# A change to a kernel

A Trainium2 kernel in Tile for eight cores. Each change is traced through the code before it is run; then its result is given, and at the end why.

## The inputs

From the reference program:

~~~python
D_MODEL = 1024
BATCH = 1
SEQ = 256
DEPTH = 2
CHUNK = 64
LRU_WIDTH = D_MODEL // 2
LRU_BLOCKS = 8
LRU_BLOCK_DIM = LRU_WIDTH // LRU_BLOCKS
CONV_WIDTH = 4
LRU_C = 8.0
SB_HEADS = 8
SB_HEAD_DIM = (D_MODEL - LRU_WIDTH) // SB_HEADS
SB_WIDTH = SB_HEADS * SB_HEAD_DIM
MIX_WIDTH = LRU_WIDTH + SB_WIDTH
IN_WIDTH = 2 * LRU_WIDTH + 3 * SB_WIDTH
Q_BLOCK = 128
D_FF = 3 * D_MODEL
N_EXPERTS = 8
TOP_K = 2
EXPERT_BLOCK = 256
N_DENSE = (DEPTH + 1) // 2
N_MOE = DEPTH // 2
NORM_EPS = 1e-6
kernel_name = 'hymba_rglru_stickbreaking_moe_trunk'
_drawn_inputs = setup_float32
def setup_float32(seed: int = 0) -> dict:
    key = jax.random.key(0)
    ks = jax.random.split(key, 24)
    f32 = jnp.float32
    nrm = lambda k, shp, sc: jax.random.normal(k, shp, f32) * sc
    a0 = jax.random.uniform(ks[9], (DEPTH, LRU_WIDTH), f32, 0.9, 0.999)
    sig = a0 ** (1.0 / LRU_C)
    lru_lambda = jnp.log(sig) - jnp.log1p(-sig)
    return {
        'x': nrm(ks[0], (BATCH, SEQ, D_MODEL), 1.0),
        'mix_norm': 1.0 + nrm(ks[1], (DEPTH, D_MODEL), 0.01),
        'w_in': nrm(ks[2], (DEPTH, D_MODEL, IN_WIDTH), D_MODEL ** -0.5),
        'conv_w': nrm(ks[3], (DEPTH, CONV_WIDTH, LRU_WIDTH), CONV_WIDTH ** -0.5),
        'conv_b': nrm(ks[4], (DEPTH, LRU_WIDTH), 0.01),
        'w_rgate': nrm(ks[5], (DEPTH, LRU_BLOCKS, LRU_BLOCK_DIM, LRU_BLOCK_DIM), LRU_BLOCK_DIM ** -0.5),
        'b_rgate': nrm(ks[6], (DEPTH, LRU_BLOCKS, LRU_BLOCK_DIM), 0.01),
        'w_igate': nrm(ks[7], (DEPTH, LRU_BLOCKS, LRU_BLOCK_DIM, LRU_BLOCK_DIM), LRU_BLOCK_DIM ** -0.5),
        'b_igate': nrm(ks[8], (DEPTH, LRU_BLOCKS, LRU_BLOCK_DIM), 0.01),
        'lru_lambda': lru_lambda,
        'lru_out_norm': 1.0 + nrm(ks[10], (DEPTH, LRU_WIDTH), 0.01),
        'sb_out_norm': 1.0 + nrm(ks[11], (DEPTH, SB_WIDTH), 0.01),
        'w_out': nrm(ks[12], (DEPTH, MIX_WIDTH, D_MODEL), MIX_WIDTH ** -0.5),
        'ffn_norm': 1.0 + nrm(ks[13], (DEPTH, D_MODEL), 0.01),
        'dense_w_gate': nrm(ks[14], (N_DENSE, D_MODEL, D_FF), D_MODEL ** -0.5),
        'dense_w_up': nrm(ks[15], (N_DENSE, D_MODEL, D_FF), D_MODEL ** -0.5),
        'dense_w_down': nrm(ks[16], (N_DENSE, D_FF, D_MODEL), D_FF ** -0.5),
        'router_w': nrm(ks[17], (N_MOE, D_MODEL, N_EXPERTS), D_MODEL ** -0.5),
        'moe_w_gate': nrm(ks[18], (N_MOE, N_EXPERTS, D_MODEL, D_FF), D_MODEL ** -0.5),
        'moe_w_up': nrm(ks[19], (N_MOE, N_EXPERTS, D_MODEL, D_FF), D_MODEL ** -0.5),
        'moe_w_down': nrm(ks[20], (N_MOE, N_EXPERTS, D_FF, D_MODEL), D_FF ** -0.5),
        'final_norm': 1.0 + nrm(ks[21], (D_MODEL,), 0.01),
    }
def setup_float32(seed=0):
    import zlib
    import numpy as np
    out = dict(_drawn_inputs(seed))
    spreads = {}
    factors = {'mix_norm': 3.086,
     'b_rgate': 8.0,
     'b_igate': 8.0,
     'lru_out_norm': 6.894,
     'sb_out_norm': 7.732,
     'ffn_norm': 4.482,
     'final_norm': 5.49}
    for name, (base, spread) in spreads.items():
        noise = np.random.default_rng([zlib.crc32(name.encode()), seed]).standard_normal(out[name].shape)
        drawn = base * np.exp(spread * noise) if base else spread * noise
        out[name] = __import__('jax').numpy.asarray(drawn.astype(out[name].dtype))
    for name, factor in factors.items():
        out[name] = (out[name] * factor).astype(out[name].dtype)
    return out
def setup_inputs():
    return {k: jnp.asarray(v).astype(jnp.bfloat16) for k, v in setup_float32(0).items()}
~~~

## The kernel

This version passes the check below.

~~~python
import ml_dtypes
import numpy as np
import concourse.bass as bass
from concourse import mybir
BF = mybir.dt.bfloat16
F16 = mybir.dt.float16
F32 = mybir.dt.float32
I16 = mybir.dt.int16
ACT = mybir.ActivationFunctionType
OP = mybir.AluOpType
AX = mybir.AxisListType
GROUPS = [list(range(8))]
EPS = 1e-6
NEG = -30720.0
NLE = "natural_log_exp_and_others"
SILU = "silu_and_others"
def input_shard_spec():
    e = ("core_a", "core_b", "hbm")
    return {
        "conv_w": (None, None, e),
        "conv_b": (None, e),
        "w_rgate": (None, e, None, None),
        "b_rgate": (None, e, None),
        "w_igate": (None, e, None, None),
        "b_igate": (None, e, None),
        "lru_lambda": (None, e),
        "lru_out_norm": (None, e),
        "sb_out_norm": (None, e),
        "w_out": (None, None, e),
        "ffn_norm": (None, e),
        "dense_w_gate": (None, None, e),
        "dense_w_up": (None, None, e),
        "dense_w_down": (None, e, None),
        "router_w": (None, e, None),
        "moe_w_gate": (None, e, None, None),
        "moe_w_up": (None, e, None, None),
        "moe_w_down": (None, e, None, None),
        "final_norm": (e,),
    }
def kernel(tc, ins, outs):
    nc = tc.nc
    V, S, G, T = nc.vector, nc.scalar, nc.gpsimd, nc.tensor
    dep = mybir.DependencyInfo(mybir.DependencyClass.Sync, mybir.DependencyReason.DATA)
    def after(d, ev):
        if ev is not None:
            tc.add_manual_dep(d.ins, ev.ins.name, dep, reason="prefetch window")
        return d
    ctx = []
    def pool(fn, **kw):
        c = fn(**kw)
        ctx.append(c)
        return c.__enter__()
    W = pool(tc.sbuf_pool, name="weights", bufs=1)
    OV = pool(tc.sbuf_pool, name="early", bufs=1)
    C = pool(tc.sbuf_pool, name="work", bufs=1)
    mcm = tc.sbuf_pool(name="mix", bufs=1)
    M = mcm.__enter__()
    ov_at = [0]
    def early(shape, dt, name):
        n = int(np.prod(shape[1:])) * 2
        t = OV.tile(shape, dt, name=name, offset=ov_at[0])
        ov_at[0] += n
        return t
    PS = pool(tc.psum_pool, name="psB", bufs=7)
    def bank(dt=F32):
        if dt == F32:
            return PS.tile([128, 512], F32, name="bank")
        return PS.tile([128, 1024], dt, name="bank")
    pid_sp = nc.sync.partition_id()
    pid_v = nc.vector.partition_id()
    pid_g = nc.gpsimd.partition_id()
    wps = PS.tile([128, 512], F32, name="warm_ps", bufs=1)
    def warmup(n):
        for _ in range(n):
            T.matmul(wps[:], lhsT=warm[:, 0:128], rhs=warm[:], start=True, stop=True)
    ms = tc.manual_schedule(engines={mybir.EngineType.PE, mybir.EngineType.Activation, mybir.EngineType.DVE})
    ms.__enter__()
    warm = W.tile([128, 512], BF, name="warm")
    V.memset(warm[:], 0.0)
    prm = W.tile([19, 128], BF, name="prm")
    V.memset(prm[:], 0.0)
    x_nat = early([128, 2, 1024], BF, "x_nat")
    xv = ins["x"][0].rearrange("(t p) d -> p t d", p=128)
    for t in range(2):
        nc.sync.dma_start(out=x_nat[:, t], in_=xv[:, t])
    ident_b = W.tile([128, 128], BF, name="ident_b")
    c_id = nc.inline_tensor(np.eye(128).astype(ml_dtypes.bfloat16), name="c_id")
    nc.scalar.dma_start(out=ident_b[:], in_=c_id[:, :])
    mrow = W.tile([16, 128], BF, name="mrow")
    nc.scalar.dma_start(out=mrow[:], in_=ins["mix_norm"].rearrange("l (k p) -> (l k) p", p=128))
    ar = np.arange(128)
    tri_np = np.where(ar[:, None] >= ar[None, :], -8.0, 0.0)
    ut_np = (ar[:, None] < ar[None, :]) * 1.0
    c_all = nc.inline_tensor(np.concatenate([tri_np, ut_np, np.eye(128), np.broadcast_to(np.arange(1.0, 257.0), (128, 256))], 1).astype(np.float16), name="c_all")
    call = W.tile([128, 640], F16, name="call")
    nc.scalar.dma_start(out=call[:], in_=c_all[:, :])
    S.preload_act_table_set(NLE)
    w_in = []
    for L in range(2):
        w_in.append(early([128, 8, 5, 64], BF, f"w_in{L}"))
    def load_w_in(L, ev=None):
        src = ins["w_in"][L].rearrange("(k p) (g c) -> g p k c", p=128, g=5)
        for g in (0, 1, 2, 3, 4):
            after(nc.sync.dma_start(out=w_in[L][:, :, g, :], in_=src[g][:, :, bass.ds(pid_sp * 64, 64)]), ev)
    load_w_in(0)
    A = nc.gpsimd.dma_start
    wri = W.tile([64, 2, 128], BF, name="wri")
    A(out=prm[0:8, 0:64], in_=ins["conv_w"].rearrange("l j c -> (l j) c"))
    A(out=prm[8:10, 0:64], in_=ins["conv_b"][:, :])
    A(out=prm[10:12, 0:64], in_=ins["b_rgate"][:, 0])
    A(out=prm[10:12, 64:128], in_=ins["b_igate"][:, 0])
    A(out=prm[12:14, 0:64], in_=ins["lru_lambda"][:, :])
    A(out=prm[14:16, 0:64], in_=ins["lru_out_norm"][:, :])
    A(out=prm[14:16, 64:128], in_=ins["sb_out_norm"][:, :])
    A(out=prm[16:18, :], in_=ins["ffn_norm"][:, :])
    A(out=prm[18:19, :], in_=ins["mix_norm"][1:2, bass.ds(pid_g * 128, 128)])
    A(out=wri[:, :, 0:64], in_=ins["w_rgate"][:, 0].rearrange("l i j -> i l j"))
    small_loads = A(out=wri[:, :, 64:128], in_=ins["w_igate"][:, 0].rearrange("l i j -> i l j"))
    ut = call[:, 128:256]
    ident_h = call[:, 256:384]
    iota = call[:, 384:640]
    wr = W.tile([128, 8], BF, name="wr")
    A(out=wr[:], in_=ins["router_w"][0])
    gbc = W.tile([128, 2, 128], BF, name="gbc")
    A(out=gbc[:, 0], in_=ins["ffn_norm"][1].partition_broadcast(128))
    A(out=gbc[:, 1], in_=ins["final_norm"][:].partition_broadcast(128))
    tri = W.tile([128, 2, 128], F32, name="tri")
    G.memset(tri[:, 1], -8.0)
    ones_h = W.tile([128, 128], F16, name="ones_h")
    G.memset(ones_h[:], 1.0)
    ident_f = W.tile([128, 128], F32, name="ident_f")
    mneg = W.tile([128, 128], BF, name="mneg")
    w_out = []
    for L in range(2):
        w_out.append(early([128, 8, 128], BF, f"w_out{L}"))
    def load_w_out(L, ev=None):
        for h in range(2):
            after(nc.sync.dma_start(out=w_out[L][64 * h:64 * h + 64], in_=ins["w_out"][L][512 * h:512 * h + 512].rearrange("(r p) c -> p r c", p=64)), ev)
    load_w_out(0, small_loads)
    dwg = early([128, 8, 384], BF, "dwg")
    dwu = early([128, 8, 384], BF, "dwu")
    dwd = early([128, 3, 1024], BF, "dwd")
    after(nc.sync.dma_start(out=dwg[:], in_=ins["dense_w_gate"][0].rearrange("(k p) f -> p k f", p=128)), small_loads)
    after(nc.sync.dma_start(out=dwu[:], in_=ins["dense_w_up"][0].rearrange("(k p) f -> p k f", p=128)), small_loads)
    after(nc.sync.dma_start(out=dwd[:], in_=ins["dense_w_down"][0].rearrange("(k p) f -> p k f", p=128)), small_loads)
    wg = W.tile([128, 8, 3072], BF, name="wg")
    wu = W.tile([128, 8, 3072], BF, name="wu")
    gv = ins["moe_w_gate"][0, 0].rearrange("(k p) f -> p k f", p=128)
    uv = ins["moe_w_up"][0, 0].rearrange("(k p) f -> p k f", p=128)
    dv = ins["moe_w_down"][0, 0].rearrange("(k p) f -> p k f", p=128)
    pieces = []
    for i in range(8):
        sl = slice(384 * i, 384 * i + 384)
        pieces.append((wg[:, :, sl], gv[:, :, sl]))
        pieces.append((wu[:, :, sl], uv[:, :, sl]))
    for i in range(8):
        sl = slice(3 * i, 3 * i + 3)
        pieces.append((i, dv[:, sl]))
    wd = [None] * 8
    pieces.reverse()
    def prefetch(n, ev):
        for _ in range(n):
            if pieces:
                o, i = pieces.pop()
                if isinstance(o, int):
                    wd[o] = OV.tile([128, 3, 1024], BF, name=f"wd{o}", offset=6144 * o)
                    o = wd[o][:]
                after(nc.sync.dma_start(out=o, in_=i), ev)
    mcol = W.tile([128, 16], F32, name="mcol")
    warmup(6)
    pt0 = bank(BF)
    T.transpose(pt0[:, 0:16], mrow[:], ident_b[0:16, 0:16])
    V.tensor_copy(mcol[:], pt0[:, 0:16])
    G.tensor_copy(tri[:, 0], call[:, 0:128])
    G.tensor_scalar(out=mneg[:], in0=call[:, 0:128], scalar1=-NEG / 8.0, scalar2=None, op0=OP.mult)
    P = W.tile([128, 19], F32, name="P")
    def params():
        pt = bank(BF)
        T.transpose(pt[:, 0:19], prm[:], ident_b[0:19, 0:19])
        V.tensor_copy(P[:], pt[:, 0:19])
        G.tensor_scalar(out=spl[:], in0=P[0:64, 12:14], scalar1=-1.0, scalar2=30.0, op0=OP.mult, op1=OP.min)
    def params2():
        S.activation(spe[:], spl[:], ACT.Exp)
        S.activation(spe[:], spe[:], ACT.Ln, bias=1.0)
        G.tensor_scalar(out=spl[:], in0=P[0:64, 12:14], scalar1=-1.0, scalar2=None, op0=OP.mult)
        V.tensor_tensor(out=spl[:], in0=spl[:], in1=spe[:], op=OP.max)
        G.tensor_scalar(out=la1[:], in0=spl[:], scalar1=-8.0, scalar2=None, op0=OP.mult)
        G.tensor_scalar(out=la2[:], in0=spl[:], scalar1=-16.0, scalar2=None, op0=OP.mult)
    wrif = W.tile([64, 2, 128], F32, name="wrif")
    G.tensor_copy(wrif[:], wri[:])
    wrf = W.tile([128, 8], F32, name="wrf")
    G.tensor_copy(wrf[:], wr[:])
    blk = W.tile([128, 2], BF, name="blk")
    G.memset(blk[:], 0.0)
    G.memset(blk[0:64, 0:1], 1.0)
    G.memset(blk[64:128, 1:2], 1.0)
    epsb = W.tile([128, 1], F32, name="epsb")
    G.memset(epsb[:], EPS)
    one_eps = W.tile([128, 1], F32, name="one_eps")
    G.memset(one_eps[:], 1.0 + 2.0 ** -23)
    spl = W.tile([64, 2], F32, name="spl")
    spe = W.tile([64, 2], F32, name="spe")
    la1 = W.tile([64, 2], F32, name="la1")
    la2 = W.tile([64, 2], F32, name="la2")
    def rsqrt_nat(ss, n, scale, nm):
        r = C.tile([128, n], F32, name="r" + nm)
        S.activation(r[:], ss, ACT.Ln, bias=epsb[:], scale=scale)
        S.activation(r[:], r[:], ACT.Exp, scale=-0.5)
        return r
    mhalf = W.tile([128, 2], F32, name="mhalf")
    G.memset(mhalf[:], -0.5)
    def rsqrt_pool(ss, scale):
        r = C.tile([128, 2], F32, name="rpool")
        G.tensor_scalar(out=r[:], in0=ss, scalar1=scale, scalar2=EPS, op0=OP.mult, op1=OP.add)
        G.tensor_tensor(out=r[:], in0=r[:], in1=mhalf[:], op=OP.pow)
        return r
    def bcast_rows(r, nm):
        ps = bank()
        for t in range(2):
            T.matmul(ps[:, 128 * t:128 * t + 128], lhsT=r[:, t:t + 1].to_broadcast([128, 128]), rhs=ident_f[:], start=True, stop=True)
        o = C.tile([128, 256], F32, name="bc" + nm)
        S.copy(o[:], ps[:, 0:256])
        return o
    def gather(mine, F, nm):
        ev = C.tile([128, 8, F], I16, name="ev" + nm)
        with tc.collective(replica_groups=GROUPS, shared_outs=[ev[:]], sems=1) as cc:
            (rs,) = cc.sems
            inc = cc.remote_dma_broadcast_einops(ev[:], mine[:], remote_sem=rs, repeat="R p f -> S p R f")
            cc.wait_inc(rs, inc, acquire=[ev[:]])
        return ev[:, :, 0:256].bitcast(F16), ev[:, :, 256:F].bitcast(F32)
    def exchange(send, nm):
        ev = C.tile([128, 8, 256], F16, name="ex" + nm)
        with tc.collective(replica_groups=GROUPS, shared_outs=[ev[:]], sems=1) as cc:
            (rs,) = cc.sems
            inc = cc.remote_dma_broadcast_einops(ev[:], send[:], remote_sem=rs, rearrange="R p S f -> S p R f")
            cc.wait_inc(rs, inc, acquire=[ev[:]])
        return ev
    def f32view(t, n):
        return t.bitcast(F32)
    xs = W.tile([128, 2, 128], F32, name="xs")
    def in_proj_k(L, k, ps2, h, lo_):
        w = w_in[L]
        T.matmul(ps2[0][:, 0:256], lhsT=w[:, k, 0:2, :], rhs=h, start=(k == 0), stop=(k == 7))
        T.matmul(ps2[1][:, 0:256], lhsT=w[:, k, 2:4, :], rhs=h, start=(k == 0), stop=(k == 7 and lo_ is None))
        if lo_ is not None:
            T.matmul(ps2[1][:, 0:256], lhsT=w[:, k, 2:4, :], rhs=lo_, start=False, stop=(k == 7))
    def mixer(L, ps2, hp, rn, rbc_f):
        psa, psq = ps2
        w = w_in[L]
        rbc = rbc_f()
        psv = bank()
        for t in range(2):
            for k in range(8):
                T.matmul(psv[:, 64 * t:64 * t + 64], lhsT=hp(k)[:, 128 * t:128 * t + 128], rhs=w[:, k, 4, :], start=(k == 0), stop=(k == 7))
        gr_ = M.tile([64, 256], F32, name="graw")
        S.copy(gr_[:], psa[64:128, 0:256])
        v = M.tile([128, 2, 64], F32, name="v")
        for t in range(2):
            S.activation(v[:, t], psv[:, 64 * t:64 * t + 64], ACT.Copy, scale=rn[:, t:t + 1])
        xp = M.tile([64, 260], F32, name="xp")
        V.memset(xp[:, 0:4], 0.0)
        qk = M.tile([64, 2, 256], F32, name="qk")
        V.tensor_tensor(out=qk[:, 0], in0=psq[0:64, 0:256], in1=rbc[0:64], op=OP.mult)
        V.tensor_tensor(out=qk[:, 1], in0=psq[64:128, 0:256], in1=rbc[64:128], op=OP.mult)
        V.tensor_tensor(out=xp[:, 4:260], in0=psa[0:64, 0:256], in1=rbc[0:64], op=OP.mult)
        if L == 0:
            params()
        gt = M.tile([64, 256], F32, name="gt")
        gi = M.tile([64, 256], F32, name="gi")
        gs = M.tile([64, 256], F32, name="gs")
        k2 = 2.0 * 0.7978845608028654
        G.tensor_tensor(out=gt[:], in0=gr_[:], in1=rbc[0:64], op=OP.mult)
        G.tensor_tensor(out=gi[:], in0=gt[:], in1=gt[:], op=OP.mult)
        G.tensor_scalar(out=gi[:], in0=gi[:], scalar1=0.044715 * k2, scalar2=k2, op0=OP.mult, op1=OP.add)
        G.tensor_tensor(out=gi[:], in0=gi[:], in1=gt[:], op=OP.mult)
        G.tensor_scalar(out=gi[:], in0=gi[:], scalar1=-40.0, scalar2=None, op0=OP.max)
        def scores(ps, last):
            T.matmul(ps[:, 0:256], lhsT=qk[:, 1, 0:128], rhs=qk[:, 0, :], start=True, stop=False)
            T.matmul(ps[:, 256:384], lhsT=qk[:, 1, 128:256], rhs=qk[:, 0, 128:256], start=False, stop=False)
            T.matmul(ps[:, 0:128], lhsT=ident_b[:], rhs=mneg[:], start=False, stop=False)
            T.matmul(ps[:, 256:384], lhsT=ident_b[:], rhs=mneg[:], start=False, stop=last)
        warmup(2)
        z = bank()
        scores(z, True)
        z2 = bank()
        scores(z2, False)
        warmup(1)
        xc = M.tile([64, 256], F32, name="xc")
        zc = M.tile([128, 384], F32, name="zc")
        sp = M.tile([128, 384], F32, name="sp")
        ri = M.tile([128, 256], F32, name="ri")
        def tap(j):
            V.scalar_tensor_tensor(out=xc[:], in0=xp[:, 1 + j:257 + j], scalar=P[0:64, 4 * L + j:4 * L + j + 1], in1=xc[:], op0=OP.mult, op1=OP.add)
        V.tensor_scalar(out=xc[:], in0=xp[:, 1:257], scalar1=P[0:64, 4 * L:4 * L + 1], scalar2=P[0:64, 8 + L:9 + L], op0=OP.mult, op1=OP.add)
        tap(1)
        V.tensor_scalar(out=zc[:], in0=z[:, 0:384], scalar1=240.0, scalar2=None, op0=OP.min)
        S.activation(zc[:], zc[:], ACT.Exp, scale=0.125)
        S.activation(zc[:], zc[:], ACT.Ln, bias=1.0)
        tap(2)
        tap(3)
        if L == 0:
            params2()
        psr = bank()
        T.matmul(psr[:, 0:256], lhsT=wrif[:, L, :], rhs=xc[:], start=True, stop=True)
        V.scalar_tensor_tensor(out=sp[:], in0=z[:, 0:384], scalar=0.125, in1=zc[:], op0=OP.mult, op1=OP.max)
        V.tensor_scalar(out=ri[:], in0=psr[:, 0:256], scalar1=P[:, 10 + L:11 + L], scalar2=-40.0, op0=OP.add, op1=OP.max)
        T.matmul(z2[:, 128:256], lhsT=tri[:, 1], rhs=sp[:, 256:384], start=False, stop=False)
        T.matmul(z2[:, 0:384], lhsT=tri[:, 0], rhs=sp[:], start=False, stop=True)
        warmup(2)
        r_ = M.tile([64, 256], F32, name="r_")
        i_ = M.tile([64, 256], F32, name="i_")
        a = M.tile([64, 256], F32, name="a")
        a2 = M.tile([64, 256], F32, name="a2")
        wt = M.tile([128, 384], F32, name="wt")
        S.activation(gi[:], gi[:], ACT.Exp, scale=-1.0)
        S.activation(ri[:], ri[:], ACT.Exp, scale=-1.0)
        S.activation(gi[:], gi[:], ACT.Ln, bias=1.0)
        S.activation(ri[:], ri[:], ACT.Ln, bias=1.0)
        S.activation(gi[:], gi[:], ACT.Exp, scale=-1.0)
        S.activation(r_[:], ri[0:64], ACT.Exp, scale=-1.0)
        S.activation(a2[:], r_[:], ACT.Exp, scale=la2[:, L:L + 1])
        S.activation(i_[:], ri[64:128], ACT.Exp, scale=-1.0)
        S.activation(a2[:], a2[:], ACT.Ln, scale=-1.0, bias=one_eps[0:64])
        S.activation(wt[:], z2[:, 0:384], ACT.Exp, scale=0.125)
        S.activation(a2[:], a2[:], ACT.Exp, scale=0.5)
        S.activation(a[:], r_[:], ACT.Exp, scale=la1[:, L:L + 1])
        ya = bank()
        T.matmul(ya[0:64, 0:256], lhsT=v[:, 0], rhs=wt[:, 0:256], start=True, stop=False)
        T.matmul(ya[0:64, 128:256], lhsT=v[:, 1], rhs=wt[:, 256:384], start=False, stop=True)
        warmup(3)
        G.tensor_tensor(out=gs[:], in0=gi[:], in1=gt[:], op=OP.mult)
        u = M.tile([64, 256], F32, name="u")
        G.tensor_tensor(out=u[:], in0=i_[:], in1=xc[:], op=OP.mult)
        V.tensor_tensor(out=u[:], in0=u[:], in1=a2[:], op=OP.mult)
        hs = M.tile([64, 256], F32, name="hs")
        V.tensor_tensor_scan(out=hs[:], data0=a[:], data1=u[:], initial=0.0, op0=OP.mult, op1=OP.add)
        pay = C.tile([128, 264], I16, name="pay")
        yl = M.tile([64, 256], F32, name="yl")
        sq = M.tile([128, 256], BF, name="sq")
        py = pay[:, 0:256].bitcast(F16)
        S.activation(sq[64:128], ya[0:64, 0:256], ACT.Square)
        S.activation(py[64:128], ya[0:64, 0:256], ACT.Copy, scale=P[64:128, 14 + L:15 + L])
        V.tensor_tensor(out=yl[:], in0=hs[:], in1=gs[:], op=OP.mult)
        S.activation(sq[0:64], yl[:], ACT.Square)
        V.tensor_scalar(out=py[0:64], in0=yl[:], scalar1=P[0:64, 14 + L:15 + L], scalar2=None, op0=OP.mult)
        pss = bank()
        for t in range(2):
            T.matmul(pss[:, 2 * t:2 * t + 2], lhsT=sq[:, 128 * t:128 * t + 128], rhs=blk[:], start=True, stop=True)
        V.tensor_copy(pay[:, 256:264].bitcast(F32), pss[:, 0:4])
        warmup(8)
        return pay
    def out_proj(L, ev, evs):
        ss = C.tile([128, 4], F32, name="ss4")
        first = V.tensor_reduce(out=ss[:], in_=evs.rearrange("p r s -> p s r"), axis=AX.X, op=OP.add)
        r = rsqrt_nat(ss[:], 4, 1.0 / 512, "y")
        if L == 0:
            S.preload_act_table_set(SILU)
        o = [bank(), bank()]
        for t in range(2):
            for hh in range(2):
                for R in range(8):
                    T.matmul(o[hh][:, 128 * t:128 * t + 128], lhsT=ev[64 * hh:64 * hh + 64, R, 128 * t:128 * t + 128], rhs=w_out[L][64 * hh:64 * hh + 64, R, :], start=(R == 0), stop=(R == 7))
        for t in range(2):
            for hh in range(2):
                V.scalar_tensor_tensor(out=xs[:, t], in0=o[hh][:, 128 * t:128 * t + 128], scalar=r[:, 2 * t + hh:2 * t + hh + 1], in1=xs[:, t], op0=OP.mult, op1=OP.add)
        return first
    junk = C.tile([128, 1024], BF, name="junk")
    def sumsq(out2, src):
        for t in range(2):
            S.activation(junk[:, 0:src.shape[-1]], src[:, t], ACT.Square, accum_out=out2[:, t:t + 1])
    def slice_T(scale_col, out):
        ps = bank()
        for t in range(2):
            T.transpose(ps[:, 128 * t:128 * t + 128], xs[:, t], ident_f[:])
        V.tensor_scalar(out=out, in0=ps[:, 0:256], scalar1=scale_col, scalar2=None, op0=OP.mult)
    def send_x(scale_col, nm):
        pay = C.tile([128, 260], I16, name="payx")
        ss = C.tile([128, 2], F32, name="ssx")
        sumsq(ss, xs)
        slice_T(scale_col, pay[:, 0:256].bitcast(F16))
        V.tensor_copy(pay[:, 256:260].bitcast(F32), ss[:])
        warmup(9)
        return gather(pay, 260, nm)
    def recv_stats(evs):
        ss = C.tile([128, 2], F32, name="ssr")
        first = V.tensor_reduce(out=ss[:], in_=evs.rearrange("p r s -> p s r"), axis=AX.X, op=OP.add)
        return first, ss
    def add_exchanged(exv, scale):
        ps = bank()
        for R in range(8):
            i = T.matmul(ps[:, 0:256], lhsT=ident_h, rhs=exv[:, R, :], start=(R == 0), stop=(R == 7))
            if R == 0:
                first = i
        if scale is None:
            V.tensor_tensor(out=xs[:], in0=ps[:, 0:256].rearrange("p (t c) -> p t c", t=2), in1=xs[:], op=OP.add)
        else:
            for t in range(2):
                V.scalar_tensor_tensor(out=xs[:, t], in0=ps[:, 128 * t:128 * t + 128], scalar=scale[:, t:t + 1], in1=xs[:, t], op0=OP.mult, op1=OP.add)
        return first
    ss0 = C.tile([128, 2], F32, name="ss0")
    hi = early([128, 8, 256], F16, "hi")
    lo = early([128, 8, 256], F16, "lo")
    S.activation(junk[:], x_nat[:, 0], ACT.Square, accum_out=ss0[:, 0:1])
    ps2 = (bank(), bank())
    for k in range(8):
        ps = bank(BF)
        for t in range(2):
            T.transpose(ps[:, 128 * t:128 * t + 128], x_nat[:, t, 128 * k:128 * k + 128], ident_b[:])
        S.activation(hi[:, k], ps[:, 0:256], ACT.Copy, scale=mcol[:, k:k + 1])
        V.scalar_tensor_tensor(out=lo[:, k], in0=ps[:, 0:256], scalar=mcol[:, k:k + 1], in1=hi[:, k], op0=OP.mult, op1=OP.subtract)
        if k == 1:
            V.tensor_copy(ident_f[:], call[:, 256:384])
        if k >= 3:
            warmup(1)
        if k >= 4:
            in_proj_k(0, k - 4, ps2, hi[:, k - 4], lo[:, k - 4])
    for k in range(4, 8):
        in_proj_k(0, k, ps2, hi[:, k], lo[:, k])
    V.tensor_copy(xs[:], x_nat[:, :, bass.ds(pid_v * 128, 128)])
    S.activation(junk[:], x_nat[:, 1], ACT.Square, accum_out=ss0[:, 1:2])
    rn = rsqrt_nat(ss0[:], 2, 1.0 / 1024, "x")
    pay = mixer(0, ps2, lambda k: hi[:, k, :], rn, lambda: bcast_rows(rn, "x"))
    ev, evs = gather(pay, 264, "y")
    first = out_proj(0, ev, evs)
    prefetch(1, first)
    ev, evs = send_x(P[:, 16:17], "x")
    first, ss = recv_stats(evs)
    load_w_in(1, first)
    load_w_out(1, first)
    prefetch(2, first)
    rn = rsqrt_pool(ss[:], 1.0 / 1024)
    hid = M.tile([128, 3, 256], F16, name="hid0")
    for m in range(3):
        gu = bank()
        for j, wt_ in enumerate((dwg, dwu)):
            for k in range(8):
                T.matmul(gu[:, 256 * j:256 * j + 256], lhsT=wt_[:, k, 128 * m:128 * m + 128], rhs=ev[:, k, 0:256], start=(k == 0), stop=(k == 7))
            if m == 0 and j == 0:
                rb = bcast_rows(rn, "f")
        gr = M.tile([128, 256], F32, name="gr")
        V.tensor_tensor(out=gr[:], in0=gu[:, 0:256], in1=rb[:], op=OP.mult)
        S.activation(gr[:], gr[:], ACT.Silu)
        V.tensor_tensor(out=hid[:, m], in0=gu[:, 256:512], in1=gr[:], op=OP.mult)
    S.preload_act_table_set(NLE)
    snd = C.tile([128, 8, 2, 128], F16, name="snd")
    yd = [[bank(), bank()] for _ in range(2)]
    for m in range(3):
        for t in range(2):
            for n in range(2):
                T.matmul(yd[t][n][:], lhsT=hid[:, m, 128 * t:128 * t + 128], rhs=dwd[:, m, 512 * n:512 * n + 512], start=(m == 0), stop=(m == 2))
    for t in range(2):
        V.tensor_copy(snd[:, 0:4, t, :], yd[t][0][:].rearrange("p (s c) -> p s c", s=4))
        S.copy(snd[:, 4:8, t, :], yd[t][1][:].rearrange("p (s c) -> p s c", s=4))
    warmup(12)
    exv = exchange(snd[:].rearrange("p s t c -> p s (t c)"), "a")
    first = add_exchanged(exv, rn)
    prefetch(1, first)
    ev, evs = send_x(P[:, 18:19], "x")
    first, ss = recv_stats(evs)
    prefetch(4, first)
    rn = rsqrt_nat(ss[:], 2, 1.0 / 1024, "x")
    ps2 = (bank(), bank())
    for k in range(8):
        in_proj_k(1, k, ps2, ev[:, k, :], None)
    pay = mixer(1, ps2, lambda k: ev[:, k, :], rn, lambda: bcast_rows(rn, "x"))
    ev, evs = gather(pay, 264, "y")
    first = out_proj(1, ev, evs)
    prefetch(1, first)
    NF = 256 + 36
    paym = C.tile([128, NF], I16, name="paym")
    st = paym[:, 256:NF].bitcast(F32)
    ssm = C.tile([128, 2], F32, name="ssm")
    sumsq(ssm, xs)
    xT = M.tile([128, 256], F32, name="xT")
    slice_T(P[:, 17:18], xT[:])
    psl = bank()
    for t in range(2):
        T.matmul(psl[:, 8 * t:8 * t + 8], lhsT=xT[:, 128 * t:128 * t + 128], rhs=wrf[:], start=True, stop=True)
    V.tensor_tensor(out=paym[:, 0:256].bitcast(F16).rearrange("p (t c) -> p t c", t=2), in0=xs[:], in1=gbc[:, 0:1, :].to_broadcast([128, 2, 128]), op=OP.mult)
    V.tensor_copy(st[:, 16:18], ssm[:])
    V.tensor_copy(st[:, 0:16], psl[:, 0:16])
    warmup(9)
    ev, evs = gather(paym, NF, "m")
    red = C.tile([128, 18], F32, name="red")
    first = V.tensor_reduce(out=red[:], in_=evs.rearrange("p r s -> p s r"), axis=AX.X, op=OP.add)
    prefetch(100, first)
    rm = rsqrt_nat(red[:, 16:18], 2, 1.0 / 1024, "m")
    lg = red[:, 0:16].rearrange("p (t e) -> p t e", t=2)
    mx = C.tile([128, 2, 8], F32, name="mx")
    for t in range(2):
        V.max(out=mx[:, t], in_=lg[:, t])
    le = C.tile([128, 2], F32, name="le")
    V.tensor_copy(le[:], lg[:, :, bass.ds(pid_v, 1)].rearrange("p t o -> p (t o)"))
    sel = C.tile([128, 2], F16, name="sel")
    V.tensor_tensor(out=sel[:], in0=le[:], in1=mx[:, :, 1], op=OP.is_ge)
    pp = bank()
    T.matmul(pp[:, 0:2], lhsT=ut, rhs=sel[:], start=True, stop=False)
    T.matmul(pp[:, 1:2], lhsT=ones_h[:], rhs=sel[:, 0:1], start=False, stop=False)
    T.matmul(pp[:, 8:9], lhsT=ones_h[:], rhs=sel[:, 0:1], start=False, stop=False)
    T.matmul(pp[:, 8:9], lhsT=ones_h[:], rhs=sel[:, 1:2], start=False, stop=True)
    warmup(1)
    pos = C.tile([128, 2], F32, name="pos")
    V.scalar_tensor_tensor(out=pos[:], in0=pp[:, 0:2], scalar=1.0, in1=sel[:], op0=OP.add, op1=OP.mult)
    cnt = C.tile([1, 2], mybir.dt.int32, name="cnt")
    V.tensor_scalar(out=cnt[:, 0:1], in0=pp[0:1, 8:9], scalar1=128.0, scalar2=None, op0=OP.is_gt)
    ex = C.tile([128, 4], F32, name="ex")
    V.tensor_tensor(out=ex[:, 0:2], in0=le[:], in1=mx[:, :, 0], op=OP.subtract)
    V.tensor_tensor(out=ex[:, 2:4], in0=mx[:, :, 1], in1=mx[:, :, 0], op=OP.subtract)
    for h in range(2):
        V.tensor_tensor(out=ex[:, 2 * h:2 * h + 2], in0=ex[:, 2 * h:2 * h + 2], in1=rm[:], op=OP.mult)
    S.activation(ex[:], ex[:], ACT.Exp)
    gate = C.tile([128, 2], F32, name="gate")
    V.tensor_scalar(out=gate[:], in0=ex[:, 2:4], scalar1=1.0, scalar2=None, op0=OP.add)
    S.preload_act_table_set(SILU)
    V.reciprocal(gate[:], gate[:])
    V.tensor_tensor(out=gate[:], in0=gate[:], in1=ex[:, 0:2], op=OP.mult)
    mcm.__exit__(None, None, None)
    E_ = pool(tc.sbuf_pool, name="moe", bufs=1, reuse_waits="tile")
    def expert_pass(base, CC, first_pass, last_pass, nm):
        Pr = E_.tile([128, 2, CC], F16, name="Pr")
        Pg = E_.tile([128, 2, CC], F16, name="Pg")
        for t in range(2):
            V.tensor_scalar(out=Pr[:, t], in0=iota[:, base:base + CC], scalar1=pos[:, t:t + 1], scalar2=rm[:, t:t + 1], op0=OP.is_equal, op1=OP.mult)
            V.tensor_scalar(out=Pg[:, t], in0=iota[:, base:base + CC], scalar1=pos[:, t:t + 1], scalar2=gate[:, t:t + 1], op0=OP.is_equal, op1=OP.mult)
        hT = E_.tile([128, 8, CC], F16, name="hT")
        for q in range(2):
            ph = bank()
            for R in range(4 * q, 4 * q + 4):
                for t in range(2):
                    T.matmul(ph[:, (R % 4) * CC:(R % 4 + 1) * CC], lhsT=ev[:, R, 128 * t:128 * t + 128], rhs=Pr[:, t], start=(t == 0), stop=(t == 1))
            V.tensor_copy(hT[:, 4 * q:4 * q + 4], ph[:, 0:4 * CC].rearrange("p (r c) -> p r c", r=4))
        PT = E_.tile([CC, 256], F16, name="PT")
        pt_ = bank(F16)
        for t in range(2):
            T.transpose(pt_[0:CC, 128 * t:128 * t + 128], Pg[:, t], ident_h)
        V.tensor_copy(PT[:], pt_[0:CC, 0:256])
        hidm = E_.tile([128, 24, CC], F16, name="hidm")
        for m2 in range(12):
            gu = bank()
            guv = gu[:, 0:4 * CC].rearrange("p (j m c) -> p j m c", j=2, m=2)
            for mm in range(2):
                m = 2 * m2 + mm
                for j, wt_ in enumerate((wg, wu)):
                    for k in range(8):
                        T.matmul(guv[:, j, mm], lhsT=wt_[:, k, 128 * m:128 * m + 128], rhs=hT[:, k], start=(k == 0), stop=(k == 7))
            sg = E_.tile([128, 2, CC], F32, name="sg", bufs=2)
            S.activation(sg[:], guv[:, 0], ACT.Silu)
            V.tensor_tensor(out=hidm[:, 2 * m2:2 * m2 + 2], in0=guv[:, 1], in1=sg[:], op=OP.mult)
        ysb = E_.tile([CC, 1024], F16, name="ysb")
        yp = [bank(), bank()]
        for k in range(24):
            for n in range(2):
                T.matmul(yp[n][0:CC, :], lhsT=hidm[:, k], rhs=wd[k // 3][:, k % 3, 512 * n:512 * n + 512], start=(k == 0), stop=(k == 23))
        V.tensor_copy(ysb[:, 0:512], yp[0][0:CC, :])
        S.copy(ysb[:, 512:1024], yp[1][0:CC, :])
        return PT, ysb
    PT, ysb = expert_pass(0, 128, True, True, "a")
    S.preload_act_table_set(NLE)
    snd = C.tile([128, 8, 2, 128], F16, name="snd")
    for t in range(2):
        for n in range(2):
            ps = bank()
            T.matmul(ps[:], lhsT=PT[:, 128 * t:128 * t + 128], rhs=ysb[:, 512 * n:512 * n + 512], start=True, stop=True)
            if n == 0:
                V.tensor_copy(snd[:, 0:4, t, :], ps[:].rearrange("p (s c) -> p s c", s=4))
            else:
                S.copy(snd[:, 4:8, t, :], ps[:].rearrange("p (s c) -> p s c", s=4))
    exv = exchange(snd[:].rearrange("p s t c -> p s (t c)"), "a")
    add_exchanged(exv, None)
    payf = C.tile([128, 260], I16, name="payf")
    ssf = C.tile([128, 2], F32, name="ssf")
    sumsq(ssf, xs)
    V.tensor_copy(payf[:, 256:260].bitcast(F32), ssf[:])
    V.tensor_tensor(out=payf[:, 0:256].bitcast(F16).rearrange("p (t c) -> p t c", t=2), in0=xs[:], in1=gbc[:, 1:2, :].to_broadcast([128, 2, 128]), op=OP.mult)
    ev, evs = gather(payf, 260, "x")
    _, ss = recv_stats(evs)
    rf = rsqrt_nat(ss[:], 2, 1.0 / 1024, "x")
    ob = E_.tile([128, 2, 8, 128], BF, name="ob")
    for t in range(2):
        V.tensor_scalar(out=ob[:, t], in0=ev[:, :, 128 * t:128 * t + 128], scalar1=rf[:, t:t + 1], scalar2=None, op0=OP.mult)
        nc.sync.dma_start(out=outs[0][0].rearrange("(t p) d -> p t d", p=128)[:, t], in_=ob[:, t].rearrange("p r c -> p (r c)"))
    ms.__exit__(None, None, None)
    for c in reversed(ctx):
        c.__exit__(None, None, None)
~~~

## The check

Each version is built for the chip and then run in the instruction-level simulator with its race detector on. The run must end, and the outputs must be finite and agree with the reference within bounds. A version can fail by a data race, a semaphore race, a deadlock, NaN or inf, wrong values, a read of memory that it has not written, or a refusal by the build. The simulator fills memory that was never written with NaN and refuses most reads of bytes that still belong to an earlier tile. Tile gives a tile its slot at its first write; tiles of one tag take their slots in the order in which the code first writes them, while other ready work may be reordered; a deadlock over slots is found when the kernel is built.

## Change 1, to the kernel above

~~~diff
--- before.py
+++ after.py
@@ -73,7 +73,7 @@
     def warmup(n):
         for _ in range(n):
             T.matmul(wps[:], lhsT=warm[:, 0:128], rhs=warm[:], start=True, stop=True)
-    ms = tc.manual_schedule(engines={mybir.EngineType.PE, mybir.EngineType.Activation, mybir.EngineType.DVE})
+    ms = tc.manual_schedule(engines={mybir.EngineType.PE, mybir.EngineType.Activation, mybir.EngineType.DVE, mybir.EngineType.Pool})
     ms.__enter__()
     warm = W.tile([128, 512], BF, name="warm")
     V.memset(warm[:], 0.0)
@@ -103,6 +103,20 @@
         for g in (0, 1, 2, 3, 4):
             after(nc.sync.dma_start(out=w_in[L][:, :, g, :], in_=src[g][:, :, bass.ds(pid_sp * 64, 64)]), ev)
     load_w_in(0)
+    tri = W.tile([128, 2, 128], F32, name="tri")
+    G.memset(tri[:, 1], -8.0)
+    ones_h = W.tile([128, 128], F16, name="ones_h")
+    G.memset(ones_h[:], 1.0)
+    blk = W.tile([128, 2], BF, name="blk")
+    G.memset(blk[:], 0.0)
+    G.memset(blk[0:64, 0:1], 1.0)
+    G.memset(blk[64:128, 1:2], 1.0)
+    epsb = W.tile([128, 1], F32, name="epsb")
+    G.memset(epsb[:], EPS)
+    one_eps = W.tile([128, 1], F32, name="one_eps")
+    G.memset(one_eps[:], 1.0 + 2.0 ** -23)
+    mhalf = W.tile([128, 2], F32, name="mhalf")
+    G.memset(mhalf[:], -0.5)
     A = nc.gpsimd.dma_start
     wri = W.tile([64, 2, 128], BF, name="wri")
     A(out=prm[0:8, 0:64], in_=ins["conv_w"].rearrange("l j c -> (l j) c"))
@@ -115,7 +129,7 @@
     A(out=prm[16:18, :], in_=ins["ffn_norm"][:, :])
     A(out=prm[18:19, :], in_=ins["mix_norm"][1:2, bass.ds(pid_g * 128, 128)])
     A(out=wri[:, :, 0:64], in_=ins["w_rgate"][:, 0].rearrange("l i j -> i l j"))
-    small_loads = A(out=wri[:, :, 64:128], in_=ins["w_igate"][:, 0].rearrange("l i j -> i l j"))
+    A(out=wri[:, :, 64:128], in_=ins["w_igate"][:, 0].rearrange("l i j -> i l j"))
     ut = call[:, 128:256]
     ident_h = call[:, 256:384]
     iota = call[:, 384:640]
@@ -123,11 +137,7 @@
     A(out=wr[:], in_=ins["router_w"][0])
     gbc = W.tile([128, 2, 128], BF, name="gbc")
     A(out=gbc[:, 0], in_=ins["ffn_norm"][1].partition_broadcast(128))
-    A(out=gbc[:, 1], in_=ins["final_norm"][:].partition_broadcast(128))
-    tri = W.tile([128, 2, 128], F32, name="tri")
-    G.memset(tri[:, 1], -8.0)
-    ones_h = W.tile([128, 128], F16, name="ones_h")
-    G.memset(ones_h[:], 1.0)
+    small_loads = A(out=gbc[:, 1], in_=ins["final_norm"][:].partition_broadcast(128))
     ident_f = W.tile([128, 128], F32, name="ident_f")
     mneg = W.tile([128, 128], BF, name="mneg")
     w_out = []
@@ -188,16 +198,6 @@
         G.tensor_scalar(out=la2[:], in0=spl[:], scalar1=-16.0, scalar2=None, op0=OP.mult)
     wrif = W.tile([64, 2, 128], F32, name="wrif")
     G.tensor_copy(wrif[:], wri[:])
-    wrf = W.tile([128, 8], F32, name="wrf")
-    G.tensor_copy(wrf[:], wr[:])
-    blk = W.tile([128, 2], BF, name="blk")
-    G.memset(blk[:], 0.0)
-    G.memset(blk[0:64, 0:1], 1.0)
-    G.memset(blk[64:128, 1:2], 1.0)
-    epsb = W.tile([128, 1], F32, name="epsb")
-    G.memset(epsb[:], EPS)
-    one_eps = W.tile([128, 1], F32, name="one_eps")
-    G.memset(one_eps[:], 1.0 + 2.0 ** -23)
     spl = W.tile([64, 2], F32, name="spl")
     spe = W.tile([64, 2], F32, name="spe")
     la1 = W.tile([64, 2], F32, name="la1")
@@ -207,8 +207,6 @@
         S.activation(r[:], ss, ACT.Ln, bias=epsb[:], scale=scale)
         S.activation(r[:], r[:], ACT.Exp, scale=-0.5)
         return r
-    mhalf = W.tile([128, 2], F32, name="mhalf")
-    G.memset(mhalf[:], -0.5)
     def rsqrt_pool(ss, scale):
         r = C.tile([128, 2], F32, name="rpool")
         G.tensor_scalar(out=r[:], in0=ss, scalar1=scale, scalar2=EPS, op0=OP.mult, op1=OP.add)
@@ -238,16 +236,18 @@
     def f32view(t, n):
         return t.bitcast(F32)
     xs = W.tile([128, 2, 128], F32, name="xs")
-    def in_proj_k(L, k, ps2, h, lo_):
-        w = w_in[L]
-        T.matmul(ps2[0][:, 0:256], lhsT=w[:, k, 0:2, :], rhs=h, start=(k == 0), stop=(k == 7))
-        T.matmul(ps2[1][:, 0:256], lhsT=w[:, k, 2:4, :], rhs=h, start=(k == 0), stop=(k == 7 and lo_ is None))
-        if lo_ is not None:
-            T.matmul(ps2[1][:, 0:256], lhsT=w[:, k, 2:4, :], rhs=lo_, start=False, stop=(k == 7))
-    def mixer(L, ps2, hp, rn, rbc_f):
+    def mixer(L, ps2, hp, lo_part, rn_f):
         psa, psq = ps2
         w = w_in[L]
-        rbc = rbc_f()
+        for k in range(8):
+            T.matmul(psa[:, 0:256], lhsT=w[:, k, 0:2, :], rhs=hp(k), start=(k == 0), stop=(k == 7))
+        for k in range(8):
+            T.matmul(psq[:, 0:256], lhsT=w[:, k, 2:4, :], rhs=hp(k), start=(k == 0), stop=(k == 7 and lo_part is None))
+        rn = rn_f()
+        rbc = bcast_rows(rn, "x")
+        if lo_part is not None:
+            for k in range(8):
+                T.matmul(psq[:, 0:256], lhsT=w[:, k, 2:4, :], rhs=lo_part(k), start=False, stop=(k == 7))
         psv = bank()
         for t in range(2):
             for k in range(8):
@@ -279,12 +279,9 @@
             T.matmul(ps[:, 256:384], lhsT=qk[:, 1, 128:256], rhs=qk[:, 0, 128:256], start=False, stop=False)
             T.matmul(ps[:, 0:128], lhsT=ident_b[:], rhs=mneg[:], start=False, stop=False)
             T.matmul(ps[:, 256:384], lhsT=ident_b[:], rhs=mneg[:], start=False, stop=last)
-        warmup(2)
         z = bank()
         scores(z, True)
-        z2 = bank()
-        scores(z2, False)
-        warmup(1)
+        warmup(2)
         xc = M.tile([64, 256], F32, name="xc")
         zc = M.tile([128, 384], F32, name="zc")
         sp = M.tile([128, 384], F32, name="sp")
@@ -293,17 +290,15 @@
             V.scalar_tensor_tensor(out=xc[:], in0=xp[:, 1 + j:257 + j], scalar=P[0:64, 4 * L + j:4 * L + j + 1], in1=xc[:], op0=OP.mult, op1=OP.add)
         V.tensor_scalar(out=xc[:], in0=xp[:, 1:257], scalar1=P[0:64, 4 * L:4 * L + 1], scalar2=P[0:64, 8 + L:9 + L], op0=OP.mult, op1=OP.add)
         tap(1)
-        V.tensor_scalar(out=zc[:], in0=z[:, 0:384], scalar1=240.0, scalar2=None, op0=OP.min)
-        S.activation(zc[:], zc[:], ACT.Exp, scale=0.125)
-        S.activation(zc[:], zc[:], ACT.Ln, bias=1.0)
         tap(2)
         tap(3)
-        if L == 0:
-            params2()
         psr = bank()
         T.matmul(psr[:, 0:256], lhsT=wrif[:, L, :], rhs=xc[:], start=True, stop=True)
+        z2 = bank()
+        scores(z2, False)
+        V.tensor_scalar(out=zc[:], in0=z[:, 0:384], scalar1=240.0, scalar2=None, op0=OP.min)
+        V.tensor_scalar(out=ri[:], in0=psr[:, 0:256], scalar1=P[:, 10 + L:11 + L], scalar2=-40.0, op0=OP.add, op1=OP.max)
         V.scalar_tensor_tensor(out=sp[:], in0=z[:, 0:384], scalar=0.125, in1=zc[:], op0=OP.mult, op1=OP.max)
-        V.tensor_scalar(out=ri[:], in0=psr[:, 0:256], scalar1=P[:, 10 + L:11 + L], scalar2=-40.0, op0=OP.add, op1=OP.max)
         T.matmul(z2[:, 128:256], lhsT=tri[:, 1], rhs=sp[:, 256:384], start=False, stop=False)
         T.matmul(z2[:, 0:384], lhsT=tri[:, 0], rhs=sp[:], start=False, stop=True)
         warmup(2)
@@ -312,12 +307,16 @@
         a = M.tile([64, 256], F32, name="a")
         a2 = M.tile([64, 256], F32, name="a2")
         wt = M.tile([128, 384], F32, name="wt")
+        S.activation(zc[:], zc[:], ACT.Exp, scale=0.125)
+        if L == 0:
+            params2()
+        S.activation(zc[:], zc[:], ACT.Ln, bias=1.0)
+        S.activation(ri[:], ri[:], ACT.Exp, scale=-1.0)
         S.activation(gi[:], gi[:], ACT.Exp, scale=-1.0)
-        S.activation(ri[:], ri[:], ACT.Exp, scale=-1.0)
+        S.activation(ri[:], ri[:], ACT.Ln, bias=1.0)
         S.activation(gi[:], gi[:], ACT.Ln, bias=1.0)
-        S.activation(ri[:], ri[:], ACT.Ln, bias=1.0)
+        S.activation(r_[:], ri[0:64], ACT.Exp, scale=-1.0)
         S.activation(gi[:], gi[:], ACT.Exp, scale=-1.0)
-        S.activation(r_[:], ri[0:64], ACT.Exp, scale=-1.0)
         S.activation(a2[:], r_[:], ACT.Exp, scale=la2[:, L:L + 1])
         S.activation(i_[:], ri[64:128], ACT.Exp, scale=-1.0)
         S.activation(a2[:], a2[:], ACT.Ln, scale=-1.0, bias=one_eps[0:64])
@@ -328,9 +327,9 @@
         T.matmul(ya[0:64, 0:256], lhsT=v[:, 0], rhs=wt[:, 0:256], start=True, stop=False)
         T.matmul(ya[0:64, 128:256], lhsT=v[:, 1], rhs=wt[:, 256:384], start=False, stop=True)
         warmup(3)
-        G.tensor_tensor(out=gs[:], in0=gi[:], in1=gt[:], op=OP.mult)
         u = M.tile([64, 256], F32, name="u")
         G.tensor_tensor(out=u[:], in0=i_[:], in1=xc[:], op=OP.mult)
+        G.tensor_tensor(out=gs[:], in0=gi[:], in1=gt[:], op=OP.mult)
         V.tensor_tensor(out=u[:], in0=u[:], in1=a2[:], op=OP.mult)
         hs = M.tile([64, 256], F32, name="hs")
         V.tensor_tensor_scan(out=hs[:], data0=a[:], data1=u[:], initial=0.0, op0=OP.mult, op1=OP.add)
@@ -410,16 +409,11 @@
         V.scalar_tensor_tensor(out=lo[:, k], in0=ps[:, 0:256], scalar=mcol[:, k:k + 1], in1=hi[:, k], op0=OP.mult, op1=OP.subtract)
         if k == 1:
             V.tensor_copy(ident_f[:], call[:, 256:384])
-        if k >= 3:
+        if k >= 2:
             warmup(1)
-        if k >= 4:
-            in_proj_k(0, k - 4, ps2, hi[:, k - 4], lo[:, k - 4])
-    for k in range(4, 8):
-        in_proj_k(0, k, ps2, hi[:, k], lo[:, k])
     V.tensor_copy(xs[:], x_nat[:, :, bass.ds(pid_v * 128, 128)])
     S.activation(junk[:], x_nat[:, 1], ACT.Square, accum_out=ss0[:, 1:2])
-    rn = rsqrt_nat(ss0[:], 2, 1.0 / 1024, "x")
-    pay = mixer(0, ps2, lambda k: hi[:, k, :], rn, lambda: bcast_rows(rn, "x"))
+    pay = mixer(0, ps2, lambda k: hi[:, k, :], lambda k: lo[:, k, :], lambda: rsqrt_nat(ss0[:], 2, 1.0 / 1024, "x"))
     ev, evs = gather(pay, 264, "y")
     first = out_proj(0, ev, evs)
     prefetch(1, first)
@@ -456,13 +450,11 @@
     first = add_exchanged(exv, rn)
     prefetch(1, first)
     ev, evs = send_x(P[:, 18:19], "x")
+    wrf = W.tile([128, 8], F32, name="wrf")
+    G.tensor_copy(wrf[:], wr[:])
     first, ss = recv_stats(evs)
     prefetch(4, first)
-    rn = rsqrt_nat(ss[:], 2, 1.0 / 1024, "x")
-    ps2 = (bank(), bank())
-    for k in range(8):
-        in_proj_k(1, k, ps2, ev[:, k, :], None)
-    pay = mixer(1, ps2, lambda k: ev[:, k, :], rn, lambda: bcast_rows(rn, "x"))
+    pay = mixer(1, (bank(), bank()), lambda k: ev[:, k, :], None, lambda: rsqrt_nat(ss[:], 2, 1.0 / 1024, "x"))
     ev, evs = gather(pay, 264, "y")
     first = out_proj(1, ev, evs)
     prefetch(1, first)
~~~

### Trace

1. Hunks in the diff's order.
- `tc.manual_schedule(engines={...})` gains `EngineType.Pool`, so GpSimd work also goes in code order.
- The memsets of `tri[:, 1]`, `ones_h`, `blk`, `epsb`, `one_eps`, `mhalf` move ahead of the Pool DMAs. `small_loads` now names the `gbc[:, 1]` load instead of the `w_igate` load.
- `wrf` and the old places of those memsets go; `wrf` reappears after the second `send_x`.
- `in_proj_k` is removed; `mixer(L, ps2, hp, lo_part, rn_f)` holds the projection into `psa` and `psq`, the `rn_f()` call and `bcast_rows`.
- In `mixer`: `warmup` counts change, `z2` gets its bank after `psr`, and the Exp and Ln on `zc` move below `sp` and the `tri` matmuls. `params2()` moves between them.
- The order of the `ri`/`gi` activations swaps; so does the order of `gs` and `u` on GpSimd.
- Both call sites of `mixer` change to the new signature.

2. Pool memsets and names. `tri[:, 1]` and `tri[:, 0]` are still written before the `tri` matmuls, the latter by `G.tensor_copy(tri[:, 0], call[:, 0:128])`. `epsb` is written before the first `rsqrt_nat`, `mhalf` before `rsqrt_pool`. `wrf` is now written by `G.tensor_copy(wrf[:], wr[:])` and first read by the `psl` matmul much later. All names resolve.

3. `small_loads`. Do the sync loads of `w_out`, `dwg`, `dwu`, `dwd` wait on something that waits on them? The `gbc[:, 1]` load reads an input and writes a weight tile; nothing in its path needs the sync queue's later loads. No cycle there.

4. Projection. `psa` runs k = 0..7 with start at 0 and stop at 7. `psq` runs k = 0..7 from `hp`, then, for L = 0, eight more with `start=False` from `lo_part`, stop at the last. Between them `bcast_rows` starts a group, but in its own `bank()`. The PSUM page says a `first_mm` clears only its own 2 KiB bank, so `psq` keeps its sum. `hi` and `lo` for all k are written in the preceding loop. Sound.

5. Banks. `ps2` is requested before the transpose loop but first written after it, and the slot is taken at first write. Up to `z2` the live ones are at most `psa`, `psq`, the broadcast bank, `psv`, `pt`, `z`, `psr`, `z2`; `psa`, `psq` and `psv` are drained by `gr_`, `qk`, `xp` and `v`, none of which needs `z2`. With seven slots the eighth first write waits only for readers already issued. No slot cycle is seen.

6. Pool order against `params2`. Pool order is: `spl` (params), `gt`, four `gi` ops, `spl` again, `la1`, `la2`, `u`, `gs`. The V `max` on `spl` waits on `spe`, which Scalar makes after only the `zc` Exp and the two `spe` activations. The `a2` activation needs `la2` and sits later on Scalar. `u` needs `i_` and `xc`, `gs` needs the final `gi`; both come from Scalar work that does not wait on them. No circle.

7. The softplus chain. The changed code reads, in program order:
`V.tensor_scalar(out=zc[:], in0=z[:, 0:384], scalar1=240.0, ...)`,
`V.tensor_scalar(out=ri[:], ...)`,
`V.scalar_tensor_tensor(out=sp[:], in0=z[:, 0:384], scalar=0.125, in1=zc[:], op0=OP.mult, op1=OP.max)`,
two `tri` matmuls, and only then `S.activation(zc[:], zc[:], ACT.Exp, scale=0.125)` and the Ln.
Which `zc` does `sp` take? Dependencies follow the order in which accesses are traced: `sp` has a read-after-write on the min, and the Exp has a write-after-read on `sp`. So `sp` reads the clamped scores, not ln(1 + exp(z/8)). After the Exp and Ln, `zc` is read by nobody. Ordering is complete, so this is no race; the value is wrong.

8. How large is the error? `sp` is now max(z/8, min(z, 240)). For a masked entry, `mneg` adds tri·3840 = -8·3840 = -30720 to `z` through `ident_b`, where key >= query. There `sp` becomes about max(-3840, -30720) = -3840. In the old code Exp gave 0, Ln(1) gave 0 and the max gave 0, so masked keys added nothing.

9. Carry that into `z2[:, 0:384] += tri[:, 0].T @ sp`, with `tri[k, s] = -8` for k >= s. For query q and key s < q in the first block, masked keys k = q..127 each add -8·(-3840) = +30720.
- q = 1, s = 0: 127 masked keys, about +3.9 million.
- q = 64, s = 0: 64 masked keys, about +1.97 million.
- q = 127, s = 0: one masked key, +30720 plus scores of ordinary size.
The sums are finite in fp32. The block of queries 128..255 with keys 128..255 adds the same kind of term, and `tri[:, 1]`, all -8, also carries it to columns 128..255 for keys 0..127 (q = 255 there has one masked key, +30720).

10. Then `S.activation(wt[:], z2[:, 0:384], ACT.Exp, scale=0.125)` takes arguments from 3840 (one masked key) up to about 488 thousand. fp32 exp overflows near 88.7, and nothing clamps `z2`. Most of `wt` therefore becomes +inf. Could the hardware table saturate to a finite maximum? The ScalarE page names the overflow far positive and gives exp of +Inf as its special result, but does not spell out the high-saturation value. An fp32 exponential of 3840 has no finite value, so inf is the natural outcome.

11. `ya` multiplies `wt` by `v`, whose entries have both signs. inf·positive plus inf·negative gives NaN. `sq` and `py` (fp16) carry it, `pss` sums it, and the gather spreads it to every core in layer 0. Even a finite maximum in `wt` would overflow in `Square` or in the fp16 copy.

12. Remaining places. The swapped `ri` and `gi` activations each keep their Exp, Ln, Exp order; `r_` and `i_` read `ri` after its Ln. `gs` after `u` writes a separate tile and is read later by `yl`. `psr` uses `xc` after `tap(3)`. The L = 1 call passes `None` for `lo_part` and stops `psq` at k = 7.

13. Weighing. No build refusal, slot cycle or unordered access came out of steps 2 to 6 and 12. The moved Exp and Ln are certain on every schedule, since code order fixes which `zc` feeds `sp`. The effect is a wrong softplus with -3840 at masked keys, which drives `wt` past the fp32 range in the first mixer. The forecast is inf, then NaN, ahead of any finite comparison with the reference.

Verdict before the run: it produces NaN or inf (chance of passing: 2 in 100).

### Result

The version produced NaN or inf.

~~~text
concourse.bass_interp.WorkerFailure: Worker process crashed during simulation: 1 (exit code 1), 2 (exit code 1), 3 (exit code 1), 4 (exit code 1), 5 (exit code 1), 6 (exit code 1), 7 (exit code 1), 8 (exit code 1)
Worker 1 raised bass_rust.NonfiniteError: dt.float32@bank_349_set:[[512, 128], [1, 384]]_acted has 48777 nonfinite elements, 99.237060546875%
(The other workers' errors are in this exception's `raised`, and on stderr.)
~~~

## Trying a fix

Step 7 found it: `sp` takes `zc` before its moved Exp and Ln. The `[1, 384]` bank on 128 partitions is `z2`, read by the `wt` Exp: 48777 of 49152 elements overflow. The repair keeps the new order but puts `params2()` and both activations ahead of `sp`.

~~~diff
--- before.py
+++ after.py
@@ -299,4 +299,8 @@
         V.tensor_scalar(out=zc[:], in0=z[:, 0:384], scalar1=240.0, scalar2=None, op0=OP.min)
         V.tensor_scalar(out=ri[:], in0=psr[:, 0:256], scalar1=P[:, 10 + L:11 + L], scalar2=-40.0, op0=OP.add, op1=OP.max)
+        S.activation(zc[:], zc[:], ACT.Exp, scale=0.125)
+        if L == 0:
+            params2()
+        S.activation(zc[:], zc[:], ACT.Ln, bias=1.0)
         V.scalar_tensor_tensor(out=sp[:], in0=z[:, 0:384], scalar=0.125, in1=zc[:], op0=OP.mult, op1=OP.max)
         T.matmul(z2[:, 128:256], lhsT=tri[:, 1], rhs=sp[:, 256:384], start=False, stop=False)
@@ -308,8 +312,4 @@
         a2 = M.tile([64, 256], F32, name="a2")
         wt = M.tile([128, 384], F32, name="wt")
-        S.activation(zc[:], zc[:], ACT.Exp, scale=0.125)
-        if L == 0:
-            params2()
-        S.activation(zc[:], zc[:], ACT.Ln, bias=1.0)
         S.activation(ri[:], ri[:], ACT.Exp, scale=-1.0)
         S.activation(gi[:], gi[:], ACT.Exp, scale=-1.0)
~~~

`sp` again becomes the softplus: at masked keys Exp gives 0, Ln(1) gives 0 and the max gives 0, so `z2` gains no huge term. On the Vector engine the `spl` max now precedes `sp`; it waits only for `spe` and for the Pool write of `spl`, neither of which needs `sp`. `z` stays live until `sp`, and seven banks still suffice. The remaining risk is a second fault in the new Pool order, hidden by the early stop. Chance of passing: 88 in 100.

The patched version passed the check.

The pass confirms the cause: with the Exp and Ln of `zc` ahead of `sp`, the softplus is right, and the patch cures the fault. It gives up only the place of `sp` ahead of those activations, which was the fault; the rest of the change stays. Moving `sp`, the `tri` matmuls and `warmup(2)` below the Ln would serve as well. The patched version was not run on a chip.

## Why change 1 failed

A read takes the value of the last write that the code places before it. The old code placed the Exp and Ln of `zc` before `sp`; that order alone protected the value, and the same tracing of accesses now fixes the wrong one. On a chip the run would be harmed too: the weights would be built from the wrong `sp`, whatever value the table gives on overflow.

The trace in hindsight. Step 7 decided it, and steps 8 to 10 carried it to the overflow. Step 10's "arguments from 3840 (one masked key)" is false: `z2` also holds its own mask of -30720, so in row 127 of columns 0..127 and 256..383 it cancels the one masked key's +30720, and the argument is about 0. That gives 256 finite entries. Step 10's upper end counts 127 masked keys; `tri[:, 1]` carries all 128 of query 128 into column 128, a masked term of 128 x 3840 = 491,520 before the unmasked scores are taken off. The remaining 119 finite entries likely come from large positive unmasked scores, which step 9 calls "of ordinary size" without a count; this was not run. Step 6's "after only the `zc` Exp and the two `spe` activations" is false: the `gr_` and `v` copies precede them on Scalar. Its "both come from Scalar work" leaves out that `xc` is written by Vector. The NaN of step 11 was not reached; the run stopped at `wt`. The patched version keeps the rest of the change and passes, which settles for the checker the doubts about banks, Pool order and `small_loads`.

To carry over. When a change reorders instructions that update one tile in place, or moves a read of that tile past them, check for each reader which of the tile's successive values it now takes, since the dependencies follow the new code order and no race is reported.
